# A change to a kernel

A Trainium2 kernel in raw Bass. Each change is traced through the code before it is run; then its result is given, and at the end why.

## The inputs

From the reference program:

~~~python
D_MODEL = 1024
BATCH = 1
SEQ = 256
DEPTH = 2
GRID_W = 64
WIN_H_MAX = 8
WIN_W = 16
COL_BLOCK = 16
COL_SLAB = 32
NA_HEADS = 8
NA_HEAD_DIM = 64
NA_WIDTH = NA_HEADS * NA_HEAD_DIM
GLA_HEADS = 4
GLA_DK = 64
GLA_DV = 128
GLA_QK_WIDTH = GLA_HEADS * GLA_DK
GLA_V_WIDTH = GLA_HEADS * GLA_DV
GLA_GATE_RANK = 16
GLA_TAU = 16.0
GLA_CHUNK = 64
MIX_WIDTH = NA_WIDTH + GLA_V_WIDTH
IN_SPLITS = (NA_WIDTH, NA_WIDTH, NA_WIDTH,
             GLA_QK_WIDTH, GLA_QK_WIDTH,
             GLA_V_WIDTH, GLA_V_WIDTH,
             GLA_GATE_RANK, GLA_GATE_RANK)
IN_WIDTH = sum(IN_SPLITS)
D_FF = 2816
EPS = 1e-6
NEG_INF = -1e30
D_MIX = D_MODEL
HEAD_DIM = 64
FOX_WIDTH = D_MIX // 4
DIL_WIDTH = D_MIX // 4
HGRN_WIDTH = D_MIX // 2
FOX_HEADS = FOX_WIDTH // HEAD_DIM
DIL_HEADS = DIL_WIDTH // HEAD_DIM
HGRN_EXPAND = 128
HGRN_HEADS = HGRN_WIDTH // HGRN_EXPAND
HGRN_VDIM = HGRN_WIDTH // HGRN_HEADS
HGRN_FDIM = HGRN_HEADS * HGRN_EXPAND
HGRN_CHUNK = 64
Q_BLOCK = 128
def setup_inputs(seed=0):
    out = dict(first_inputs(seed))
    for name, value in second_inputs(seed + 1).items():
        if name != "x":
            out[name + "_2"] = value
    return out
def setup_inputs(seed=0):
    import zlib
    import numpy as np
    out = dict(_drawn_inputs(seed))
    spreads = {}
    factors = {'ffn1_norm': 3.252,
     'na_gain': 2.78,
     'b_gate_f': 3.546,
     'b_gate_b': 3.711,
     'gla_gain': 5.325,
     'ffn2_norm': 5.462,
     'ffn1_norm_2': 4.959,
     'mix_norm_2': 3.894,
     'hgrn_lower_bounds_2': 33.114,
     'hgrn_out_norm_2': 27.297,
     'ffn2_norm_2': 5.774,
     'final_norm_2': 8.327}
    for name, (base, spread) in spreads.items():
        noise = np.random.default_rng([zlib.crc32(name.encode()), seed]).standard_normal(out[name].shape)
        drawn = base * np.exp(spread * noise) if base else spread * noise
        out[name] = jnp.asarray(drawn.astype(out[name].dtype))
    for name, factor in factors.items():
        out[name] = (out[name] * factor).astype(out[name].dtype)
    return out
~~~

## The kernel

This version passes the check below. Parts that the changes do not touch are left out, as marked.

~~~python
import numpy as np
import concourse.bass as bass
from concourse import mybir
from contextlib import ExitStack
F32 = mybir.dt.float32
F32R = mybir.dt.float32r
BF16 = mybir.dt.bfloat16
I32 = mybir.dt.int32
U8 = mybir.dt.uint8
ALU = mybir.AluOpType
ACT = mybir.ActivationFunctionType
AX = mybir.AxisListType
P = 128
T = 256
D = 1024
KC = D // P
FF = 2816
GROUPS = FF // 256
LAYERS = 2
# ... lines 20 to 28 left out
MASKED = [32, 16, 8, 4, 2, 1]
SPAN_AFTER = [{i + 2: i for i in range(9)}, {i + 5: i for i in range(9)}]
ITEM_AFTER = [{i + 4: i for i in range(8)}, {6: 0, 7: 1, 8: 2, 10: 3, 11: 4, 12: 5, 13: 6, 14: 7}]
TURN_AFTER = [{i + 1: n for i, n in items.items()} for items in ITEM_AFTER]
# ... lines 33 to 46 stand in the diff
    else:
        base = {"fq": 0, "fk": 256, "fv": 512, "dq": 772, "dk": 1028, "dv": 1284,
                "hq": 1540, "hf": 2052, "hi": 2564, "hg": 3076}
    return base[name[:2]] + (256 * int(name[2]) if name[2:] in ("0", "1") else 0)
# ... lines 51 to 53 left out
def build(nc, stream, xt, params, final_gain, code_w, gate_w, forget_w, rpb,
          lower, positions, forget_bias, c_square, c_level, c_col, c_att, c_freq, c_sel, c_reset, out):
    ctx = ExitStack()
    with ctx:
        def sb(name, shape, dt=F32):
            return ctx.enter_context(nc.sbuf_tensor(name, shape, dt))
        def sem(name):
            return ctx.enter_context(nc.semaphore(name))
        raw = [sb(f"raw{s}", [P, UNIT]) for s in range(RAW)]
        w_hi = [sb(f"w_hi{s}", [P, UNIT], F32R) for s in range(SLOTS)]
        w_lo = [sb(f"w_lo{s}", [P, UNIT], F32R) for s in range(SLOTS)]
        x = sb("x", [P, 2, D])
        h = sb("h", [P, KC, T])
        h_hi = sb("h_hi", [P, KC, T], F32R)
        h_lo = sb("h_lo", [P, KC, T], F32R)
        scratch = sb("scratch", [P, 2, 512])
        gate_s, act = [scratch[:, i, :].rearrange("p (t n) -> p t n", t=2) for i in range(2)]
        act_hi = [sb(f"act_hi{i}", [P, 2, T], F32R) for i in range(2)]
        act_lo = [sb(f"act_lo{i}", [P, 2, T], F32R) for i in range(2)]
# ... lines 73 to 78 stand in the diff
        square = sb("square", [P, 2, P])
        ident, ones = square[:, 0, :], square[:, 1, :]
        rot_m = sb("rot_m", [P, P])
        level = sb("level", [P, 2, len(MASKED), 64], U8)
        diag = sb("diag", [P, 64])
        reset = sb("reset", [P, T])
        cos_sin = sb("cos_sin", [P, 2, T])
        par_all = sb("par_all", [P, 2 * LAYERS, PN])
        freq = sb("freq", [P, 1])
        eps = sb("eps", [P, 1])
        lb = sb("lb", [P, LAYERS, 4])
# ... lines 90 to 110 left out
        fgain = part(0, D)
# ... lines 112 to 127 left out
        fw = part(9216 + T, KC, 4)
        fc = part(15360, 2, T)[0:4]
        sel = sb("sel", [4, 4])
        near = sb("near", [P, 2, 4, 64])
        banks = ctx.enter_context(nc.psum_tensor("bank", [P, 8, 512], F32))
        bank = [banks[:, i, :] for i in range(8)]
        PB, PD, PX = bank[0:2], bank[2:6], bank[6:8]
# ... lines 135 to 140 stand in the diff
        hi_done, lo_done, used = sem("hi_done"), sem("lo_done"), sem("used")
        x_in = [sem(f"x_in{i}") for i in range(4)]
        tile_ready, a_ready, at_ready = sem("tile_ready"), sem("a_ready"), sem("at_ready")
        ahi_ready, alo_ready = sem("ahi_ready"), sem("alo_ready")
        acc_done, x_ready, sq_done, ms_ready, rms_ready = sem("acc_done"), sem("x_ready"), sem("sq_done"), sem("ms_ready"), sem("rms_ready")
        xt_ready, hhi_ready, hlo_ready = sem("xt_ready"), sem("hhi_ready"), sem("hlo_ready")
        code_split, fgain_loaded = sem("code_split"), sem("fgain_loaded")
        evicted, pair_half, pair_evicted = sem("evicted"), sem("pair_half"), sem("pair_evicted")
        rs_made, rs_ready = sem("rs_made"), sem("rs_ready")
        code_ready, code_copied, z_ready = sem("code_ready"), sem("code_copied"), sem("z_ready")
        logit_ready, softplus_ready = sem("logit_ready"), sem("softplus_ready")
        d_ready, e_ready, qks_ready, span_ready, span_copied = sem("d_ready"), sem("e_ready"), sem("qks_ready"), sem("span_ready"), sem("span_copied")
        o_ready, o_sq, o_ms, o_rs = sem("o_ready"), sem("o_sq"), sem("o_ms"), sem("o_rs")
        o_ln, o_read = sem("o_ln"), sem("o_read")
        mix_ready, mixhi_ready, mixlo_ready = sem("mix_ready"), sem("mixhi_ready"), sem("mixlo_ready")
        score_ready, max_ready, exp_ready, p_ready = sem("score_ready"), sem("max_ready"), sem("exp_ready"), sem("p_ready")
        pt_ready, pt_copied, head_ready, head_copied = sem("pt_ready"), sem("pt_copied"), sem("head_ready"), sem("head_copied")
        nsq, nms, nrs = sem("nsq"), sem("nms"), sem("nrs")
        rot_ready, rot_done, lb_step, ang_ready, trig_ready = sem("rot_ready"), sem("rot_done"), sem("lb_step"), sem("ang_ready"), sem("trig_ready")
        sig_done = sem("sig_done")
        const_set, stored, bias_masked = sem("const_set"), sem("stored"), sem("bias_masked")
        near_copied = sem("near_copied")
        gsilu, rg_done = sem("gsilu"), sem("rg_done")
        heads_done = sem("heads_done")
        z_less, z_exp = sem("z_less"), sem("z_exp")
        forget_ready, sig_ready, gate_ready = sem("forget_ready"), sem("sig_ready"), sem("gate_ready")
        sum_ready = sem("sum_ready")
        rows_ready, fox_ready = sem("rows_ready"), sem("fox_ready")
# ... lines 169 to 178 left out
        def norm_no(b, L, j):
            return 3 * (2 * b + L) + j
        def x_no(b, L, j):
            return 7 * b + 3 * L + j
        def last_row(nn):
            b, L, j = nn // 6, nn // 3 % 2, nn % 3
            return mix_use(b, L, len(MIX[b]) + UNITS_OUT - 1) if j == 1 else ffn_use(b, L, j // 2, "down", GROUPS - 1)
# ... lines 186 to 189 left out
        def mix_no(b, L, r):
            return 4 * L + r + 1 if b == 0 else 4 * LAYERS + 2 * L + r
        def ffn_no(b, L, j, g):
            return (4 * b + 2 * L + j) * GROUPS + g
        def keys(b, tile):
            return P if b == 1 and tile == 0 else T
        def layer_no(b, L):
            return 2 * b + L
# ... lines 198 to 203 stand in the diff
            else:
                engine.wait_ge(x_ready, 4 * (v - 1) + i + 1)
        def piece(a, i):
            return a[:, i % 2, (i // 2) * 512:(i // 2) * 512 + 512]
        def turn_bank(b, item):
            return PB[0] if item >= LATE_ITEM[b] else PD[2]
        def head_bank(b, item):
            return PB[1] if item >= LATE_ITEM[b] else PD[3]
        block = ctx.enter_context(nc.Block())
        @block.sync
        def _(sp):
            def load(u):
                if u >= RAW:
                    sp.wait_ge(lo_done, u - RAW + 1)
                sp.dma_start(raw[u % RAW][:, :], stream[u, :, :]).then_inc(raw_ready[u % RAW], 16)
            load(0)
            for i in range(4):
# ... lines 221 to 228 stand in the diff
        def _(pool):
            pool.memset(eps[:, :], EPS).then_inc(const_set, 1)
            pool.memset(code_hi[:, :].bitcast(F32), 0.0).then_inc(const_set, 1)
            pool.memset(code_lo[:, :].bitcast(F32), 0.0).then_inc(const_set, 1)
            n = [0]
            def const(dst, src):
                pool.dma_start(dst, src).then_inc(consts_loaded, 16)
                n[0] += 1
            pool.wait_ge(raw_ready[RAW - 1], 16)
            const(rot_m[:, :], c_square[:, 2, :])
# ... lines 239 to 244 left out
            pool.wait_ge(consts_loaded, 16 * N_CONSTS)
            pool.tensor_copy(level[:, :, :, :].rearrange("p a b c -> p (a b c)"), level_int.bitcast(I32)).then_inc(level_ready, 1)
            for L in range(LAYERS):
# ... lines 248 to 251 left out
                for qr in range(2):
                    for hd in range(8):
                        src = bass.AP(tensor=rpb.tensor, offset=rpb.offset + (L * 8 + hd) * 465 + (5 - qr) * 31 - 48,
                                      ap=[[1, 64], [31, 6], [1, 64]])
                        pool.dma_start(bias_t[64 * qr:64 * qr + 64, hd, :, :], src).then_inc(bias_loaded, 16)
                pool.wait_ge(bias_loaded, 256 * L + 256)
                for hd in range(8):
                    one = bias_t[:, hd, :, :]
                    pool.tensor_tensor(one, one, col_mask[:, None, :].to_broadcast((P, 6, 64)), ALU.add).then_inc(bias_masked, 1)
            pool.wait_ge(heads_done, LAYERS)
            pool.dma_start(fgain, bass.AP(tensor=final_gain.tensor, offset=0, ap=[[0, P], [1, D]])).then_inc(fgain_loaded, 16)
            pool.dma_start(att_mask, c_att).then_inc(mask2_loaded, 16)
            for L in range(LAYERS):
                pool.wait_ge(heads_done, L + LAYERS)
                pool.dma_start(fw[:, :, :], forget_w[L, :, :, :]).then_inc(small_loaded, 16)
                pool.dma_start(fbias[:, :], forget_bias[L, :, :]).then_inc(small_loaded, 16)
            pool.wait_ge(heads_done, 2 * LAYERS)
            pool.dma_start(fgain, bass.AP(tensor=final_gain.tensor, offset=D, ap=[[0, P], [1, D]])).then_inc(fgain_loaded, 16)
        @block.tensor
        def _(pe):
# ... lines 272 to 279 left out
            def column_unit(dst, u, between=None):
# ... lines 281 to 288 left out
                last.then_inc(used, 1)
# ... lines 290 to 295 left out
            def row(u, i, kk, a_hi, a_lo, start, stop):
                t, half = i % 2, i // 2
                tok = slice(t * P, (t + 1) * P)
                return wide(PD[i][:, :], a_hi[:, kk, tok], a_lo[:, kk, tok], slice(kk * D + half * 512, kk * D + half * 512 + 512), u, start, stop)
            def row_unit(u, a_hi, a_lo, first, between={}):
                ready(u)
                for kk in range(2):
                    for i in range(4):
                        last = row(u, i, kk, a_hi, a_lo, first and kk == 0, False)
                        if (kk, i) == (1, 3):
                            last.then_inc(used, 1)
                        if (kk, i) in between:
                            between[kk, i]()
            def turn(nn, source, half, t):
                for c in range(4):
                    k = 4 * half + c
                    last = nc.tensor.transpose(XB[k // 2][:, (k % 2) * T + t * P:(k % 2) * T + (t + 1) * P],
                                               source[:, t, k * P:(k + 1) * P], ident)
                    if t == 1 and c % 2:
# ... lines 315 to 321 stand in the diff
                    if following is not None and i == 2:
                        v = following
                        wait_x(pe, v, 1)
                        turn(nn + 1, x, 0, 0)
                        turn(nn + 1, x, 0, 1)
                if following is not None:
                    wait_x(pe, following, 2)
                    turn(nn + 1, x, 1, 0)
            def enter(v):
# ... lines 331 to 336 stand in the diff
                def front(banks, g):
                    u = ffn_use(b, L, j, "front", g)
                    ready(u)
                    if g >= 2:
                        pe.wait_ge(a_ready, 2 * ffn_no(b, L, j, g))
                    for kk in range(4):
                        if g == 0 and kk % 2 == 0:
                            pe.wait_ge(hlo_ready, 4 * nn + kk // 2 + 1)
# ... lines 345 to 351 stand in the diff
                    u = ffn_use(b, L, j, "back", g)
                    ready(u)
                    for t in range(2):
                        for kk in range(4):
                            if g == 0 and t == 0 and kk % 2 == 0:
                                pe.wait_ge(hlo_ready, 4 * nn + 2 + kk // 2 + 1)
                            last = gate_up(banks, u, t, kk, kk + 4)
                        last.then_inc((tile_ready, used)[t], 1)
# ... lines 360 to 370 left out
                front(PD, 0)
                back(PD, 0)
                for g in range(1, GROUPS):
                    front(PB, g)
                    turn_act(g - 1)
# ... lines 376 to 382 stand in the diff
            def near_place(hd, n):
                return slice(64 * (n % 2), 64 * (n % 2) + 64), hd % 2, 64 * (2 * (n // 2) + hd // 2)
            def far_place(b, j, hd):
                return (hd % 2, P * (2 * j + hd // 2)) if b == 0 else (0, P * hd)
            def span_step(b, L, t):
# ... lines 388 to 392 left out
                src = (qk1, qk2)[b] if kind == "diag" else (qks1, qks2)[b]
                if kind == 128:
                    for j in range(2 - b):
                        for hd in range(4):
                            rows, ch = head_rows(b, hd)
                            o, at = far_place(b, j, hd)
                            last = mm(PD[o][:, at:at + P], src[rows, 1, ch, j * P:(j + 1) * P], src[rows, 0, ch, (1 - j) * P:(2 - j) * P],
                                      start=True, stop=True)
                else:
                    for pair in range(2):
                        for n2 in range(2):
                            for n in ((2 * n2, 2 * n2 + 1) if b == 0 or kind != 64 else (2 * n2,)):
                                for hd in (2 * pair, 2 * pair + 1):
                                    rows, ch = head_rows(b, hd)
                                    half, o, at = near_place(hd, n)
# ... lines 408 to 411 left out
            def recurrence_out(b, L):
# ... lines 413 to 415 left out
                for hd in range(4):
                    o = (PD, PB)[b][hd // 2]
                    at = (hd % 2) * T
# ... lines 419 to 484 left out
            def entry_unit(b, L):
                nn, v, u = norm_no(b, L, 1), x_no(b, L, 1), mix_use(b, L, 0)
# ... lines 487 to 508 left out
                last.then_inc(used, 1)
# ... lines 510 to 518 left out
            def pair_unit(b, L, i):
# ... lines 520 to 531 left out
                last.then_inc(used, 1)
# ... lines 533 to 561 left out
            def mixing(b, L):
# ... lines 563 to 576 left out
                for r in range(UNITS_OUT):
# ... lines 578 to 590 left out
                            between[1, 1] = lambda: transposes(b, L, 7)
                        row_unit(u, act_hi[r % 2], act_lo[r % 2], r == 0, between)
                        slot(b, L, nunits + r)
                    else:
# ... lines 595 to 601 stand in the diff
                    ffn(b, L, 1)
        @block.scalar
        def _(act):
            fn = nc.scalar.activation
            def split(u):
                if u >= ALL_UNITS:
                    return
                act.wait_ge(raw_ready[u % RAW], 16 * (u // RAW) + 16)
                if u >= SLOTS:
                    act.wait_ge(used, u - SLOTS + 1)
                fn(w_hi[u % SLOTS][:, :], raw[u % RAW][:, :], ACT.Copy).then_inc(hi_done, 1)
            def table(n):
                act.add_instruction(mybir.InstLoadActFuncSet(name=nc.get_next_instruction_name(), act_func_set_id=n, ins=[], outs=[]))
            def squares(v, pieces):
                for i in pieces:
                    wait_x(act, v, i)
                    fn(h[:, 2 * i:2 * i + 2, :].rearrange("p a b -> p (a b)"), piece(x, i), ACT.Square, scale=1.0 / 32, accum_out=ssq[:, i // 2, i % 2:i % 2 + 1])
                if 3 in pieces:
                    act.drain().then_inc(sq_done, 1)
            def turned_hi(b, L, j, pieces):
                nn = norm_no(b, L, j)
                for i in pieces:
# ... lines 624 to 636 stand in the diff
                act.drain()
                return fn(dst, dst, ACT.Exp, scale=-0.5)
            def ffn(b, L, j):
                v = x_no(b, L, 2 * j)
                def use_of(kind, g):
                    return ffn_use(b, L, j, kind, g)
                def gates(g):
                    for t in range(2):
                        if t == 0:
                            act.wait_ge(tile_ready, ffn_no(b, L, j, g) + 1)
                        else:
                            act.wait_ge(used, use_of("back", g) + 1)
                        src = (PD if g == 0 else PB)[t][:, 0:256]
                        fn(gate_s[:, t, :], src, ACT.Sigmoid, scale=rms[:, t:t + 1]).then_inc(sig_done, 1)
# ... lines 651 to 664 stand in the diff
                split(use_of("back", 0) + SLOTS)
                for g in range(1, GROUPS):
                    act_high(g - 1)
                    split(use_of("front", g) + SLOTS)
                    gates(g)
                    split(use_of("back", g) + SLOTS)
# ... lines 671 to 675 left out
                    if j == 0 and g == CODES_AT:
                        act.wait_ge(small_loaded, 32 * (layer_no(b, L) + 1))
                        w = (cw, fw)[b].rearrange("p k c -> p (k c)")
                        fn(code_hi[:, 0:w.shape[1]], w, ACT.Copy).then_inc(code_split, 1)
                    split(use_of("down", g - 1) + SLOTS)
            def evict_pair(b, L, i):
                dst = rv if MIX[b][i][:2] in ("gv", "hi") else av
                for t in range(2):
                    if t == 0:
                        act.wait_ge(pair_half, (pair_no(b, L, i, 0) + 1) // 2)
                    else:
                        act.wait_ge(used, mix_use(b, L, i) + 1)
                    fn(dst[:, t, :], PB[t][:, :], ACT.Copy, scale=rms[:, t:t + 1]).then_inc(pair_evicted, 1)
# ... lines 689 to 693 left out
            def softplus(t, z, no):
# ... lines 695 to 699 left out
                fn(t, t, ACT.Ln, bias=1.0).then_inc(softplus_ready, 1)
            def span_exp(b, L, t):
                act.wait_ge(d_ready, (len(STEPS) - 1) * layer_no(b, L) + t)
                fn(dec[:, :, :], dec[:, :, :], ACT.Exp, scale=(1 / 16, 1.0)[b]).then_inc(e_ready, 1)
            def span_copy(b, L, t):
                assert STEPS[t] == 64
                act.wait_ge(span_ready, len(STEPS) * layer_no(b, L) + t + 1)
                for n in range(2 - b):
                    rows = slice(64 * n, 64 * n + 64)
                    for o in range(2):
                        base = decay_A[rows, 0, o, 64 - 64 * n:T]
                        dst = bass.AP(tensor=base.tensor, offset=base.offset, ap=[base.ap[0], [4 * T + P, 2], [2 * T, 2], [1, 64]])
                        ins = fn(dst, PD[o][rows, 0:T].rearrange("p (j h t) -> p j h t", j=2, h=2), ACT.Copy)
                ins.then_inc(span_copied, 1)
            def near_copy(b, L):
                act.wait_ge(span_copied, len(STEPS) * layer_no(b, L) + 7)
                for n in range(2):
# ... lines 717 to 719 left out
                    ins = fn(dst, near[rows, :, :, :], ACT.Copy)
                ins.then_inc(near_copied, 1)
            def recurrence_squares(b, L):
                act.wait_ge(o_ready, layer_no(b, L) + 1)
                for i in range(2):
                    ins = fn(dec[:, 2 * i:2 * i + 2, :].rearrange("p a b -> p (a b)"), (PD, PB)[b][i][:, :], ACT.Square)
                ins.then_inc(o_sq, 1)
            def recurrence_rs(b, L):
                act.wait_ge(o_ms, layer_no(b, L) + 1)
                for i in range(2):
# ... lines 730 to 734 left out
                    fn(cum[:, 2 * i:2 * i + 2, :], cum[:, 2 * i:2 * i + 2, :], ACT.Exp, scale=-0.5).then_inc(o_rs, 1)
            def mixing(b, L):
                lno = layer_no(b, L)
                nn = norm_no(b, L, 1)
# ... lines 739 to 747 left out
                fn(rs[:, :], PD[3][:, 0:T], ACT.Copy).then_inc(rs_ready, 1)
                if b == 1:
                    softplus(scratch[0:4, 0, 0:T], fc[:, 0, :], LAYERS + 2 * L)
                def softmax(i):
# ... lines 752 to 754 left out
                    for e in range(2):
                        fn(scratch[:, i % 2, e * T:e * T + n], scratch[:, i % 2, e * T:e * T + n], ACT.Exp,
                           bias=stat[:, i % 2, e:e + 1], scale=-1.0, accum_out=stat[:, i % 2, 2 + e:3 + e])
                    act.drain().then_inc(exp_ready, 1)
                def normalise(i):
                    act.wait_ge(sum_ready, ACT_ITEMS * lno + i + 1)
                    for e in range(2):
                        sc = scratch[:, i % 2, e * T:e * T + keys(b, i % 2)]
                        ins = fn(sc, sc, ACT.Copy, scale=stat[:, i % 2, 2 + e:3 + e])
                    ins.then_inc(p_ready, 1)
                def copy_pt(i):
# ... lines 766 to 769 left out
                    dst, src = (a.rearrange("p (e k) -> p e k", e=2)[:, :, 0:keys(b, i % 2)] for a in (pT[:, i % 2, :], turn_bank(b, i)[:, :]))
                    fn(dst, src, ACT.Copy).then_inc(pt_copied, 1)
                def copy_head(i):
# ... lines 773 to 776 left out
                    if b == 0:
                        rev = bass.AP(tensor=dst.tensor, offset=dst.offset + 63, ap=[dst.ap[0], [64, 2], [-1, 64]])
                        fn(rev, head_bank(b, i)[:, 0:P].rearrange("p (r c) -> p r c", c=64), ACT.Copy).then_inc(head_copied, 1)
                    else:
                        fn(dst, head_bank(b, i)[:, 0:P], ACT.Copy).then_inc(head_copied, 1)
                def split_mixed(r):
# ... lines 783 to 786 left out
                    if r >= 2:
                        act.wait_ge(used, mix_use(b, L, nunits + r - 2) + 1)
                    pair = ROWS[b][r]
                    fn(act_hi[r % 2][:, :, :], h[:, 2 * pair:2 * pair + 2, :], ACT.Copy).then_inc(mixhi_ready, 1)
                def half_sigmoid(i):
                    half = i - (nunits - 2 if b == 0 else 10)
# ... lines 793 to 797 left out
                for i in range(nunits + UNITS_OUT - 1):
# ... lines 799 to 834 left out
                    if b == 1 and i == 3:
# ... lines 836 to 838 left out
                        fn(qks2[:, 0, :, :], qks2[:, 0, :, :], ACT.Ln, bias=1.0).then_inc(rg_done, 1)
                        act.wait_ge(z_less, L + 1)
                        fn(qk2[:, 1, :, :], qk2[:, 1, :, :], ACT.Exp).then_inc(z_exp, 1)
# ... lines 842 to 846 left out
                    if b == 0 and r == 0:
                        act.drain()
                        fn(na_sq[:, 3, :], h[:, 3, :], ACT.Square).then_inc(nsq, 1)
# ... lines 850 to 862 left out
                        span_exp(b, L, t + 2)
                    if b == 0 and i == nunits - 1:
                        split_mixed(1)
                    if b == 1 and r == 1:
# ... lines 867 to 878 stand in the diff
                    act.wait_ge(ang_ready, 1)
                    fn(cos_sin[:, :, :], cos_sin[:, :, :], ACT.Sin).then_inc(trig_ready, 1)
                    table(EXP_LN_SET)
                    fn(lbt[:, 0:2, :], lbt[:, 0:2, :], ACT.Exp).then_inc(lb_step, 1)
                else:
                    table(EXP_LN_SET)
                    act.wait_ge(lb_step, 3)
                    fn(lb_all[:, :, 0, :], lb_all[:, :, 0, :], ACT.Ln, scale=2.0 ** 40)
                    fn(lb_all[:, :, 1, :], lb_all[:, :, 2, :], ACT.Ln).then_inc(lb_step, 1)
                table(SIGMOID_SET)
            act.wait_ge(const_set, 3)
            act.wait_ge(first_loaded, 16 * N_FIRST)
            split(0)
            for b in range(2):
                for L in range(LAYERS):
# ... lines 894 to 901 stand in the diff
            tt, ts, stt = v.tensor_tensor, v.tensor_scalar, v.scalar_tensor_tensor
            def wide(ap, *shape):
                return ap.to_broadcast(shape)
            def split(u):
                if u >= ALL_UNITS:
                    return
                dve.wait_ge(hi_done, u + 1)
                tt(w_lo[u % SLOTS][:, :], raw[u % RAW][:, :], w_hi[u % SLOTS][:, :].bitcast(F32), ALU.subtract).then_inc(lo_done, 1)
            def update(nn, scale, pieces):
                for i in pieces:
                    if i == 3:
                        dve.wait_ge(used, last_row(nn) + 1)
                    else:
                        dve.wait_ge(acc_done, 3 * nn + i + 1)
                    stt(piece(x, i), PD[i][:, :], scale, piece(x, i), ALU.mult, ALU.add).then_inc(x_ready, 1)
            def turned_lo(b, L, j, pieces):
                nn = norm_no(b, L, j)
                for i in pieces:
# ... lines 920 to 926 stand in the diff
                dve.wait_ge(sq_done, n + 1)
                tt(msum[:, :], ssq[:, 0, :], ssq[:, 1, :], ALU.add).then_inc(ms_ready, 1)
            def ffn(b, L, j):
                nn = norm_no(b, L, 2 * j)
                v = x_no(b, L, 2 * j)
                def use_of(kind, g):
                    return ffn_use(b, L, j, kind, g)
                def gated(g):
                    no = ffn_no(b, L, j, g)
                    banks = PD if g == 0 else PB
                    for t in range(2):
                        dve.wait_ge(sig_done, 2 * no + t + 1)
                        stt(gate_s[:, t, :], banks[t][:, 0:256], rms[:, t:t + 1], gate_s[:, t, :], ALU.mult, ALU.mult)
                        dve.drain()
                        if no and t == 0:
                            dve.wait_ge(at_ready, no)
                        stt(act[:, t, :], banks[t][:, 256:512], rms[:, t:t + 1], gate_s[:, t, :], ALU.mult, ALU.mult).then_inc(a_ready, 1)
                def act_low(g):
# ... lines 945 to 963 stand in the diff
                split(use_of("back", 0) + SLOTS)
                for g in range(1, GROUPS):
                    act_low(g - 1)
                    split(use_of("front", g) + SLOTS)
                    gated(g)
                    if g == GROUPS - 1:
                        split(use_of("back", g) + SLOTS)
                        act_low(g)
                    else:
                        split(use_of("back", g) + SLOTS)
                    if (b, L, j, g) in DVE_TABLES_AT:
                        tables(DVE_TABLES_AT[b, L, j, g])
                    if j == 0 and g == CODES_AT:
# ... lines 977 to 979 left out
                        tt(code_lo[:, 0:n], w, code_hi[:, 0:n].bitcast(F32), ALU.subtract).then_inc(code_split, 1)
# ... lines 981 to 992 left out
            def span_decay(b, L, t):
# ... lines 994 to 997 left out
                if m <= 32:
# ... lines 999 to 1001 left out
                    ins = less(halves(fk, m)[0], ref, lo)
                    if b == 0:
# ... lines 1004 to 1006 left out
                        ins = less(halves(fk, m)[1], up, ref)
                elif m == 64:
                    for a in range(2):
                        v.tensor_copy(chunk(fq, 2 * a + 1), chunk(fx, 2 * a + 1))
                        ins = less(chunk(fk, 2 * a), ft[:, :, 2 * a:2 * a + 1], chunk(fx, 2 * a))
                        if b == 0:
                            less(chunk(fq, 2 * a), bt[:, :, 2 * a:2 * a + 1], chunk(bx, 2 * a))
                            ins = v.tensor_copy(chunk(fk, 2 * a + 1), chunk(bx, 2 * a + 1))
                else:
                    def add(dst, a, r):
# ... lines 1017 to 1020 left out
                    ins = less(chunk(fk, 0), ft[:, :, 4:5], chunk(fx, 0))
                    if b == 0:
# ... lines 1023 to 1025 left out
                        ins = add(chunk(fk, 3), chunk(bx, 3), bt[:, :, 2:3])
                ins.then_inc(d_ready, 1)
            def span_scale(b, L, t):
# ... lines 1029 to 1032 left out
                if b == 0:
                    tt(qks1.rearrange("p a b t -> p (a b t)"), qk1.rearrange("p a b t -> p (a b t)"),
                       dec[:, :, :].rearrange("p a t -> p (a t)"), ALU.mult).then_inc(qks_ready, 1)
# ... lines 1036 to 1040 left out
            def span_copy(b, L, t):
# ... lines 1042 to 1045 left out
                if kind == 128:
                    if b == 0:
                        for o in range(2):
                            base = decay_A[:, 0, o, P:T]
                            dst = bass.AP(tensor=base.tensor, offset=base.offset, ap=[base.ap[0], [4 * T - P, 2], [2 * T, 2], [1, P]])
                            ins = v.tensor_copy(dst, PD[o][:, :].rearrange("p (j h t) -> p j h t", j=2, h=2))
                    else:
                        ins = v.tensor_copy(decay_A[:, 0, :, P:T], PD[0][:, :].rearrange("p (h t) -> p h t", h=4))
# ... lines 1054 to 1056 left out
                src = PS[:, :, 0:T].rearrange("p o (n t) -> p o n t", t=64)
                if kind == "diag":
                    ins = tt(dst, src, wide(diag[:, None, None, :], P, 2, 4, 64), ALU.mult)
                else:
                    ins = v.copy_predicated(dst, wide(level[:, b, MASKED.index(kind), None, None, :], P, 2, 4, 64), src)
# ... lines 1062 to 1108 left out
            def evict(b, L, i):
                name = MIX[b][i]
                kind, half = name[:2], int(name[2]) if len(name) > 2 else 0
                dve.wait_ge(used, mix_use(b, L, i) + 1)
                src = banks[:, 3:5, 0:T] if i == 0 else PB[i % 2][:, :].rearrange("p (c t) -> p c t", c=2)
                pair = slice(2 * half, 2 * half + 2)
                if kind == "nq":
                    for c in range(2):
                        dst = aq[:, 2 * half + c, :]
                        rev = bass.AP(tensor=dst.tensor, offset=dst.offset + 63, ap=[dst.ap[0], [64, 4], [-1, 64]])
                        ins = stt(rev, src[:, c, :].rearrange("p (r c) -> p r c", c=64), 0.125, rs[:, :].rearrange("p (r c) -> p r c", c=64),
# ... lines 1120 to 1166 left out
            def scaled(b, L, k):
                for hd in (2 * k, 2 * k + 1):
                    src = (PD, PB)[b][hd // 2][:, (hd % 2) * T:(hd % 2 + 1) * T]
                    ins = stt(h[:, 4 + hd, :], src, gain(b, L, "rgain", hd), (cum, rg)[b][:, hd, :], ALU.mult, ALU.mult)
# ... lines 1171 to 1183 left out
            def mixing(b, L):
# ... lines 1185 to 1207 left out
                def masked(i):
# ... lines 1209 to 1215 left out
                    for e in range(2):
# ... lines 1217 to 1222 left out
                        ins = v.tensor_tensor_reduce(sc[:, e, 0:n], PX[e][:, 0:n], extra, -1.0, 3e38, ALU.add, ALU.min,
                                                     stat[:, i % 2, e:e + 1])
                    ins.then_inc(max_ready, 1)
                def normalise(i):
# ... lines 1227 to 1233 left out
                    for e in range(2):
                        sc = scratch[:, i % 2, e * T:e * T + keys(b, i % 2)]
                        ins = ts(sc, sc, stat[:, i % 2, 2 + e:3 + e], None, ALU.mult)
                    ins.then_inc(p_ready, 1)
# ... lines 1238 to 1240 left out
                for i in range((0, 5)[b], nunits + UNITS_OUT - 2):
# ... lines 1242 to 1310 left out
                    if b == 0 and r == 1:
                        dve.wait_ge(nrs, L + 1)
                        for k in range(2):
                            for c in range(2 * k, 2 * k + 2):
                                ins = stt(h[:, c, :], h[:, c, :], gain(b, L, "ogain", c), rs[:, :], ALU.mult, ALU.mult)
                            ins.then_inc(mix_ready, 1)
                        mixed_lo(b, L, 2)
                    if r == 1:
                        mixed_lo(b, L, 3)
                        dve.drain().then_inc(heads_done, 1)
                    if late and i != RECURRENCE_AFTER[b]:
                        split(mix_use(b, L, i + 3))
# ... lines 1323 to 1328 stand in the diff
                    dve.drain()
                    ts(turns, ang, 1.0 / (2 * np.pi), None, ALU.mult)
                    dve.drain()
                    ts(turns, turns, ROUND, None, ALU.add)
# ... lines 1333 to 1335 left out
                    for part_of in TWO_PI:
                        stt(ang, turns, -part_of, ang, ALU.mult, ALU.add)
# ... lines 1338 to 1346 left out
                    tt(lbt[:, 0:2, :], lb[:, :, :], wide(lbt[:, 2:3, :], P, 2, 4), ALU.subtract).then_inc(lb_step, 1)
                    for i, a in enumerate((posf, ang)):
                        ins = ts(cos_sin[:, i, :], a, PI_IN, -PI_IN, ALU.min, ALU.max)
                    ins.then_inc(ang_ready, 1)
                elif step == 1:
# ... lines 1352 to 1358 left out
                    tt(lbt[:, 2, :], lbt[:, 0, :], lbt[:, 1, :], ALU.add)
                    dve.drain()
                    tt(lb[:, 0, :], lbt[:, 0, :], lbt[:, 0, :], ALU.subtract)
                    tt(lb[:, 1, :], lbt[:, 2, :], lbt[:, 0, :], ALU.subtract)
                    dve.drain()
                    ts(lb[:, :, :], lb[:, :, :], 0.0, 1.0 - 1e-6, ALU.max, ALU.min)
                    dve.drain()
                    ts(lb_all[:, :, 2, :], lb[:, :, :], -1.0, 1.0, ALU.mult, ALU.add)
                    ts(lb_all[:, :, 0, :], lb[:, :, :], 1e-30, None, ALU.max).then_inc(lb_step, 1)
# ... lines 1368 to 1373 stand in the diff
            tt(diag[:, :], ident[:, 0:64], ident[:, 64:P], ALU.add)
            split(0)
            for b in range(2):
                for L in range(LAYERS):
# ... lines 1378 to 1392 stand in the diff
DVE_TABLES_AT = {(0, 0, 0, 1): 0, (0, 0, 0, 4): 1, (0, 0, 0, 7): 2}
ACT_TABLES_AT = {(0, 0, 0, 2): 0, (0, 0, 0, 5): 1}
ROUND = 1.5 * 2.0 ** 23
TWO_PI = [6.28125, 0.0019350051879882812, float(2 * np.pi - 6.28125 - 0.0019350051879882812)]
PI_IN = float(np.nextafter(np.float32(np.pi), np.float32(0)))
# ... lines 1398 to 1425 left out
    for at, tile, n in ((P, 0, P), (2 * P, 1, T)):
# ... lines 1427 to 1446 left out
        for L in range(LAYERS):
# ... lines 1448 to 1472 left out
def kernel(**inputs):
# ... lines 1474 to 1476 left out
    def per_part(v):
        return v.reshape(-1, P).T
# ... lines 1479 to 1482 left out
    for b, tail in enumerate(("", "_2")):
        for L in range(LAYERS):
            cols = [per_part(i[n + tail][L]) for n in ("ffn1_norm", "mix_norm", "ffn2_norm")]
            if b == 0:
# ... lines 1487 to 1493 stand in the diff
    arrays["code_w"] = np.ascontiguousarray(np.stack([column_layout(i["w_in"][L], CODE_COL, 32) for L in range(LAYERS)]))
    gate_w = np.zeros((LAYERS, 32, 512), np.float32)
    gate_w[:, 0:16, 0:256] = i["w_gate_f"]
    gate_w[:, 16:32, 256:512] = i["w_gate_b"]
    arrays["gate_w"] = gate_w
    arrays["forget_w"] = np.ascontiguousarray(np.stack([column_layout(i["w_in_2"][L], FORGET_COL, 4) for L in range(LAYERS)]))
    arrays["rpb"] = np.ascontiguousarray(i["na_rpb"].reshape(-1))
    arrays["lower"] = np.ascontiguousarray(np.stack([per_part(i["hgrn_lower_bounds_2"][L]) for L in range(LAYERS)], 1))
# ... lines 1502 to 1510 left out
~~~

## The check

Each version is built for the chip and then run in the instruction-level simulator with its race detector on. The run must end, and the outputs must be finite and agree with the reference within bounds. A version can fail by a data race, a semaphore race, a deadlock, NaN or inf, wrong values, a read of memory that it has not written, or a refusal by the build. The simulator fills memory that was never written with NaN and refuses most reads of bytes that still belong to an earlier tile. The race detector takes semaphore waits and drains, with what follows from them, as order. Queue order serves between TensorE's matmuls and transposes, except in the row-tile case below; on another engine it does not order a compute instruction's write after an earlier compute instruction's read, whatever the distance. It also counts as data races, when nothing orders them, two engines on one PSUM bank and 32-partition quadrant, reads included; two matmuls from different row tiles of one tiling mode into one bank and quadrant; and two Pool instructions in which different Q7 cores both read or both write the same 16 partitions, the cores being counted from each operand's start partition. A wait on an engine's compute instruction covers its earlier compute instructions. Most reads of SBUF or PSUM bytes last written under another tensor's name are refused, padding included.

## Change 1, to the kernel above

~~~diff
--- before.py
+++ after.py
@@ -33,14 +33,15 @@
 ROTATE_AFTER = 9
 RECURRENCE_AFTER = [10, 13]
 UNITS_OUT = 4
+LAST_ORDER = (0, 2, 1, 3)
 ROWS = [[2, 3, 0, 1], [0, 2, 3, 1]]
 LATE_ITEM = [7, 6]
 ACT_ITEMS = 6
 FFN_UNITS = 3 * GROUPS
 LAYER_UNITS = [2 * FFN_UNITS + len(m) + UNITS_OUT for m in MIX]
 ALL_UNITS = LAYERS * sum(LAYER_UNITS)
-PCOLS = {"ffn1": (0, 8), "mix": (8, 8), "ffn2": (16, 8), "ogain": (24, 4), "rgain": (28, 4), "bias": (32, 4)}
-PN = 36
+PCOLS = {"ffn1": (0, 8), "mix": (8, 8), "ffn2": (16, 8), "ogain": (24, 4), "rgain": (28, 4), "bias": (32, 4), "final": (36, 8)}
+PN = 44
 def col_source(b, name):
     if b == 0:
         base = {"nq": 0, "nk": 512, "nv": 1024, "gq": 1536, "gk": 1792, "gv": 2048, "gr": 2560}
@@ -73,6 +74,8 @@
         code_hi = sb("code_hi", [P, CODE_PAD], F32R)
         code_lo = sb("code_lo", [P, CODE_PAD], F32R)
         rms = sb("rms", [P, 2])
+        rms_final = sb("rms_final", [P, 2])
+        entry_gain = sb("entry_gain", [P, KC])
         ssq = sb("ssq", [P, 2, 2])
         msum = sb("msum", [P, 2])
         rs = sb("rs", [P, T])
@@ -135,6 +138,8 @@
         PS = banks[:, 2:4, :]
         XB, PT = bank[0:2] + bank[6:8], bank[6]
         first_loaded, level_ready = sem("first_loaded"), sem("level_ready")
+        table_loaded = sem("table_loaded")
+        y_ready = sem("y_ready")
         consts_loaded, small_loaded, bias_loaded = sem("consts_loaded"), sem("small_loaded"), sem("bias_loaded")
         mask2_loaded = sem("mask2_loaded")
         raw_ready = [sem(f"raw_ready{s}") for s in range(RAW)]
@@ -198,6 +203,10 @@
         def gain(b, L, col, k):
             at = PCOLS[col][0] + k
             return par_all[:, 2 * b + L, at:at + 1]
+        def turn_gain(b, L, j, k):
+            if (b, L, j) == (1, 0, 0):
+                return entry_gain[:, k:k + 1]
+            return gain(b, L, ("ffn1", "mix", "ffn2")[j], k)
         def wait_x(engine, v, i):
             if v == 0:
                 engine.wait_ge(x_in[i], 16)
@@ -221,8 +230,8 @@
                 sp.dma_start(piece(x, i), piece(xt, i)).then_inc(x_in[i], 16)
             for u in range(1, ALL_UNITS):
                 load(u)
-            for i in range(4):
-                wait_x(sp, 14, i)
+            for at, i in enumerate(LAST_ORDER):
+                sp.wait_ge(y_ready, at + 1)
                 sp.dma_start(piece(out, i), piece(x, i)).then_inc(stored, 16)
             sp.wait_ge(stored, 64)
         @block.gpsimd
@@ -315,7 +324,7 @@
                         last.then_inc(xt_ready, 1)
             def last_row_unit(u, a_hi, a_lo, nn, following):
                 ready(u)
-                for i in range(4):
+                for i in LAST_ORDER if u == ALL_UNITS - 1 else range(4):
                     for kk in range(2):
                         last = row(u, i, kk, a_hi, a_lo, False, kk == 1)
                     last.then_inc(used if i == 3 else acc_done, 1)
@@ -331,6 +340,8 @@
                 for i in range(3):
                     wait_x(pe, v, i)
                     turn(None, x, i // 2, i % 2)
+                for _ in range(16):
+                    nc.tensor.transpose(PD[3][:, 0:P], ident, ident)
             def ffn(b, L, j):
                 nn = norm_no(b, L, 2 * j)
                 v = x_no(b, L, 2 * j)
@@ -345,7 +356,7 @@
                         for t in range(2):
                             last = gate_up(banks, u, t, kk, kk)
                         if g == 0 and kk == 0:
-                            wait_x(pe, v, 3)
+                            wait_x(pe, v - (v == x_no(1, 0, 0)), 3)
                             turn(nn, x, 1, 1)
                     last.then_inc(used, 1)
                 def back(banks, g):
@@ -376,7 +387,7 @@
                     back(PB, g)
                     down(g - 1, {(0, 3): lambda: turn_act(GROUPS - 1)} if g == GROUPS - 1 else {})
                 pe.wait_ge(alo_ready, ffn_no(b, L, j, GROUPS - 1) + 1)
-                following = x_no(b, L, 1) if j == 0 else x_no(b, L, 3) if L + 1 < LAYERS else None
+                following = x_no(b, L, 1) if j == 0 else x_no(b, L, 3) if (b, L) != (1, LAYERS - 1) else None
                 last_row_unit(ffn_use(b, L, j, "down", GROUPS - 1), act_hi[(GROUPS - 1) % 2], act_lo[(GROUPS - 1) % 2], nn, following)
             def head_rows(b, hd):
                 return (slice(64 * (hd % 2), 64 * (hd % 2) + 64), hd // 2) if b == 0 else (slice(0, P), hd)
@@ -595,7 +606,8 @@
                         last_row_unit(u, act_hi[r % 2], act_lo[r % 2], norm_no(b, L, 1), x_no(b, L, 2))
             pe.wait_ge(first_loaded, 16 * N_FIRST)
             for b in range(2):
-                enter(x_no(b, 0, 0))
+                if b == 0:
+                    enter(x_no(b, 0, 0))
                 for L in range(LAYERS):
                     ffn(b, L, 0)
                     mixing(b, L)
@@ -624,13 +636,17 @@
                     act.wait_ge(xt_ready, 4 * nn + i + 1)
                     for c in range(2):
                         k = 2 * i + c
-                        ins = fn(h_hi[:, k, :], XB[i][:, c * T:(c + 1) * T], ACT.Copy, scale=gain(b, L, ("ffn1", "mix", "ffn2")[j], k))
+                        ins = fn(h_hi[:, k, :], XB[i][:, c * T:(c + 1) * T], ACT.Copy, scale=turn_gain(b, L, j, k))
                     ins.then_inc(hhi_ready, 1)
-            def root(n):
+            def root(n, dst=rms):
                 act.wait_ge(ms_ready, n + 1)
-                fn(rms[:, :], msum[:, :], ACT.Ln, bias=eps[:, :])
+                fn(dst[:, :], msum[:, :], ACT.Ln, bias=eps[:, :])
                 act.drain()
-                fn(rms[:, :], rms[:, :], ACT.Exp, scale=-0.5)
+                fn(dst[:, :], dst[:, :], ACT.Exp, scale=-0.5)
+                if n == x_no(1, 0, 0):
+                    act.drain()
+                    for t in range(2):
+                        fn(rms[:, t:t + 1], rms[:, t:t + 1], ACT.Copy, scale=rms_final[:, t:t + 1])
                 act.drain().then_inc(rms_ready, 1)
             def rsqrt(dst, src, scale):
                 fn(dst, src, ACT.Ln, bias=eps[:, :], scale=scale)
@@ -651,14 +667,20 @@
                 def act_high(g):
                     act.wait_ge(at_ready, ffn_no(b, L, j, g) + 1)
                     fn(act_hi[g % 2][:, :, :].rearrange("p a b -> p (a b)"), PT[:, :], ACT.Copy).then_inc(ahi_ready, 1)
-                squares(v, [0, 1])
+                entry = (b, L, j) == (1, 0, 0)
+                squares(v - entry, [0, 1])
                 turned_hi(b, L, 2 * j, [0, 1])
-                squares(v, [2, 3])
+                squares(v - entry, [2, 3])
                 turned_hi(b, L, 2 * j, [2, 3])
+                if entry:
+                    root(v - 1, rms_final)
+                    split(use_of("front", 1))
+                    squares(v, [0, 1, 2, 3])
                 if (b, L, j) == (0, 0, 0):
                     split(use_of("back", 0))
                 root(x_no(b, L, 2 * j))
-                split(use_of("front", 1))
+                if not entry:
+                    split(use_of("front", 1))
                 table(SIGMOID_SET)
                 split(use_of("front", 0) + SLOTS)
                 gates(0)
@@ -867,12 +889,15 @@
                         split_mixed(3)
                     if late:
                         split(mix_use(b, L, i + 3))
-            first = [(square[:, :, :], c_square[:, 0:2, :]), (par_all[:, :, :], params), (freq[:, :], c_freq), (lb[:, :, :], lower),
+            first = [(square[:, :, :], c_square[:, 0:2, :]), (par_all[:, :, :], params)]
+            later = [(freq[:, :], c_freq), (lb[:, :, :], lower),
                      (cos_sin[:, 0, :].bitcast(I32), bass.AP(tensor=positions.tensor, offset=0, ap=[[0, P], [1, T]]))]
-            assert len(first) == N_FIRST
+            assert len(first) == N_FIRST and len(later) == N_TABLES
             for dst, src in first:
                 act.dma_start(dst, src).then_inc(first_loaded, 16)
             table(EXP_LN_SET)
+            for dst, src in later:
+                act.dma_start(dst, src).then_inc(table_loaded, 16)
             def tables(step):
                 if step == 0:
                     table(SIN_SET)
@@ -894,8 +919,18 @@
                     ffn(b, L, 0)
                     mixing(b, L)
                     ffn(b, L, 1)
-                squares(x_no(b, LAYERS, 0), [0, 1, 2, 3])
-                root(x_no(b, LAYERS, 0))
+            n = x_no(1, LAYERS, 0)
+            for at, i in enumerate(LAST_ORDER):
+                wait_x(act, n, at)
+                fn(h[:, 2 * i:2 * i + 2, :].rearrange("p a b -> p (a b)"), piece(x, i), ACT.Square, scale=1.0 / 32, accum_out=ssq[:, i // 2, i % 2:i % 2 + 1])
+                if at % 2:
+                    t = i % 2
+                    act.drain().then_inc(sq_done, 1)
+                    act.wait_ge(ms_ready, n + t + 1)
+                    fn(rms[:, t:t + 1], msum[:, t:t + 1], ACT.Ln, bias=eps[:, :])
+                    act.drain()
+                    fn(rms[:, t:t + 1], rms[:, t:t + 1], ACT.Exp, scale=-0.5)
+                    act.drain().then_inc(rms_ready, 1)
         @block.vector
         def _(dve):
             v = nc.vector
@@ -920,7 +955,7 @@
                     dve.wait_ge(hhi_ready, 4 * nn + i + 1)
                     for c in range(2):
                         k = 2 * i + c
-                        ins = stt(h_lo[:, k, :], XB[i][:, c * T:(c + 1) * T], gain(b, L, ("ffn1", "mix", "ffn2")[j], k),
+                        ins = stt(h_lo[:, k, :], XB[i][:, c * T:(c + 1) * T], turn_gain(b, L, j, k),
                                   h_hi[:, k, :].bitcast(F32), ALU.mult, ALU.subtract)
                     ins.then_inc(hlo_ready, 1)
             def mean_square(n):
@@ -945,19 +980,30 @@
                     dve.wait_ge(ahi_ready, ffn_no(b, L, j, g) + 1)
                     hi, lo = (a[g % 2][:, :, :].rearrange("p a b -> p (a b)") for a in (act_hi, act_lo))
                     tt(lo, PT[:, :], hi.bitcast(F32), ALU.subtract).then_inc(alo_ready, 1)
-                if v > 0 and not (L == 0 and j == 0):
+                entry = (b, L, j) == (1, 0, 0)
+                if v > 0:
                     update(nn - 1, (0.5, 1.0)[j], [0, 1, 2])
                     turned_lo(b, L, 2 * j, [0])
                     update(nn - 1, (0.5, 1.0)[j], [3])
                     turned_lo(b, L, 2 * j, [1])
+                    if entry:
+                        mean_square(v - 1)
                     split(use_of("back", 0))
                     turned_lo(b, L, 2 * j, [2, 3])
+                    if entry:
+                        dve.wait_ge(fgain_loaded, 16)
+                        dve.wait_ge(rms_ready, v)
+                        for i in range(4):
+                            stt(piece(x, i), piece(x, i), rms_final[:, i % 2:i % 2 + 1], fgain[:, (i // 2) * 512:(i // 2) * 512 + 512],
+                                ALU.mult, ALU.mult).then_inc(x_ready, 1)
+                        split(use_of("front", 1))
                     mean_square(v)
                 else:
                     turned_lo(b, L, 2 * j, [0, 1, 2, 3])
                     mean_square(v)
                     split(use_of("back", 0))
-                split(use_of("front", 1))
+                if not entry:
+                    split(use_of("front", 1))
                 split(use_of("front", 0) + SLOTS)
                 dve.wait_ge(rms_ready, v + 1)
                 gated(0)
@@ -1323,6 +1369,7 @@
             def tables(step):
                 if step == 0:
                     posf, ang, turns = aq[:, 0, :], aq[:, 1, :], aq[:, 2, :]
+                    dve.wait_ge(table_loaded, 16 * N_TABLES)
                     v.tensor_copy(posf, cos_sin[:, 0, :].bitcast(I32))
                     dve.drain()
                     ts(ang, posf, freq[:, :], None, ALU.mult)
@@ -1368,6 +1415,7 @@
                 else:
                     dve.wait_ge(lb_step, 4)
                     dve.wait_ge(trig_ready, 1)
+                    tt(entry_gain[:, :], par_all[:, LAYERS, PCOLS["ffn1"][0]:PCOLS["ffn1"][0] + KC], par_all[:, 0, PCOLS["final"][0]:PCOLS["final"][0] + KC], ALU.mult)
                     ts(lb_all[:, :, 0, :], lb_all[:, :, 0, :], float(40 * np.log(2.0)), None, ALU.subtract)
                     dve.drain()
             dve.wait_ge(first_loaded, 16 * N_FIRST)
@@ -1378,15 +1426,28 @@
                     ffn(b, L, 0)
                     mixing(b, L)
                     ffn(b, L, 1)
-                nn, n = norm_no(b, LAYERS, 0), x_no(b, LAYERS, 0)
-                update(nn - 1, 0.5, [0, 1, 2, 3])
-                mean_square(n)
-                dve.wait_ge(fgain_loaded, 16 * b + 16)
-                dve.wait_ge(rms_ready, n + 1)
-                for i in range(4):
-                    stt(piece(x, i), piece(x, i), rms[:, i % 2:i % 2 + 1], fgain[:, (i // 2) * 512:(i // 2) * 512 + 512], ALU.mult, ALU.mult)\
-                        .then_inc(x_ready, 1)
-N_FIRST, N_CONSTS = 5, 5
+            nn, n = norm_no(1, LAYERS, 0), x_no(1, LAYERS, 0)
+            dve.wait_ge(fgain_loaded, 32)
+            def last_update(at):
+                i = LAST_ORDER[at]
+                if at == 3:
+                    dve.wait_ge(used, last_row(nn - 1) + 1)
+                else:
+                    dve.wait_ge(acc_done, 3 * (nn - 1) + at + 1)
+                stt(piece(x, i), PD[i][:, :], 0.5, piece(x, i), ALU.mult, ALU.add).then_inc(x_ready, 1)
+            def last_norm(t):
+                dve.wait_ge(sq_done, n + t + 1)
+                tt(msum[:, t:t + 1], ssq[:, 0, t:t + 1], ssq[:, 1, t:t + 1], ALU.add).then_inc(ms_ready, 1)
+                dve.wait_ge(rms_ready, n + t + 1)
+                for half in range(2):
+                    i = 2 * half + t
+                    stt(piece(x, i), piece(x, i), rms[:, t:t + 1], fgain[:, half * 512:half * 512 + 512], ALU.mult, ALU.mult).then_inc(y_ready, 1)
+            for at in range(3):
+                last_update(at)
+            last_norm(0)
+            last_update(3)
+            last_norm(1)
+N_FIRST, N_TABLES, N_CONSTS = 2, 3, 5
 SIN_SET = 9
 CODE_PAD = 32 * (KC - 1) + P
 CODES_AT = 8
@@ -1487,7 +1548,8 @@
                 cols += [per_part(i["na_gain"][L])] + [per_part(i["gla_gain"][L])] * 4
                 cols += [per_part(i["b_gate_f"][L]), per_part(i["b_gate_b"][L])]
             else:
-                cols += [per_part(i["hgrn_out_norm_2"][L])] * 2 + [per_part(i["hgrn_out_norm_2"][L])]
+                cols += [per_part(i["hgrn_out_norm_2"][L])] * 3
+            cols += [per_part(i["final_norm" + tail])]
             pars.append(np.concatenate(cols, 1))
     arrays["params"] = np.ascontiguousarray(np.stack(pars, 1))
     arrays["final_gain"] = np.ascontiguousarray(np.stack([i["final_norm"], i["final_norm_2"]]))
~~~

### Trace

1. Hunks in order.
- Constants: `LAST_ORDER = (0, 2, 1, 3)`; `PCOLS` gains "final" (36, 8); `PN` 36 to 44.
- New SBUF `rms_final` [P,2] and `entry_gain` [P,8]; new semaphores `table_loaded`, `y_ready`.
- `turn_gain` picks `entry_gain` for (1,0,0).
- SP stores wait `y_ready`, in `LAST_ORDER`.
- PE: the last unit's order; 16 transposes into `PD[3]` (bank 5); front waits x version 6 at block 1; `following` now exists at the end of block 0; `enter` runs for b == 0 only.
- ACT: `turned_hi` gain, `root(n, dst)`, the entry path, startup DMAs split 2 + 3, a new tail.
- DVE: `turned_lo` gain, the entry path, table wait, `entry_gain` product, a new tail.
- Host: parameter columns.

2. Parameter widths. For b = 0: 24 columns of norms, 4 of `na_gain`, 4 of `gla_gain` (128/128 each), and 2 + 2 of bias make 36; `final_norm` adds 8, so 44. For b = 1 the list `* 3` equals the old `* 2` plus one, so 36 stays and 8 follow. "final" at (36, 8) matches. `par_all[:, LAYERS, ...]` is index 2 = 2*1+0, the ffn1 gain of block 1; `par_all[:, 0, final]` is block 0's final gain. The SBUF growth is 128 + 8 + 32 bytes per partition before padding; the total cannot be formed from the printed lines.

3. Startup. `first_loaded` now reaches 32 = 16*N_FIRST after square and `par_all`. Do any early readers need freq, lb or positions? The printed readers are in DVE `tables(0)`, behind `dve.wait_ge(table_loaded, 16 * N_TABLES)` = 48, three DMAs. ACT touches `cos_sin` only after `ang_ready` and `lbt` after DVE's work. The ident that the warm transposes read is in the first two DMAs, and PE waits for 32. Some table lines are left out, but they lie behind the same wait.

4. Warm transposes: fp32 ident into bank 5, SBUF operands, full array, same form as `turn`. Nobody else touches bank 5 then; later PE writes to it follow in queue order, which serves on TensorE.

5. `entry_gain`: written in DVE `tables(2)`, at (0,0,0,7), followed by `dve.drain()`. ACT's first read is at (1,0,0), after waits on later DVE increments such as `x_ready` 21. Both readers use it as a [P,1] scalar. It is written before any read.

6. Numbers at the entry: v = x_no(1,0,0) = 7, nn = 6. PE at the end of block 0: nn = 5, `following` = x_no(0,1,3) = 6, so it waits `x_ready` 22 and 23 and turns three quarters. In front(0) it waits version 7-1 = 6, piece 3, `x_ready` 24, and turns the last quarter. `xt_ready` still gains four for norm 6. The banks XB (0, 1, 6, 7) are refilled after `alo_ready` of group 10, the route that the L = 0 to L = 1 step already takes.

7. DVE at the entry: update(5, 0.5, [0,1,2]) gives `x_ready` 21..23, `turned_lo([0])`, update piece 3 gives 24, `turned_lo([1])`, `mean_square(6)` waits `sq_done` 7. ACT: squares(6,[0,1]), `turned_hi([0,1])`, squares(6,[2,3]) whose drain makes `sq_done` 7, then `turned_hi([2,3])`. Is there a cycle? `sq_done` 7 needs only x pieces and `turned_hi([0,1])`, whose quarters PE turns in the last row unit, before any new split. DVE then splits back 0 and goes on. PE needs the front 0 weights for the last quarter. The splits of fronts ahead are issued in the previous ffn; some of those lines are left out, but the order of calls there is unaltered. No cycle appears.

8. In-place normalisation of x at the entry. Writer: DVE `stt(piece(x, i), ...)` after `dve.wait_ge(rms_ready, v)` = 7. Could PE or ACT still read version 6? ACT raises `rms_ready` to 7 in `root(6, rms_final)`, after `turned_hi([2,3])` waited `xt_ready` 28, so all PE turns are done, and after its own squares, drained. DVE's own piece 3 came before ACT's wait on 24. All four overlaps are ordered by `rms_ready`. `fgain` holds the first gain: Pool sends it after `heads_done` 2, `fgain_loaded` 16; the second load waits `heads_done` 4, which DVE raises far after these reads.

9. Second statistic. `x_ready` goes to 25..28; ACT squares(7) waits for them. Overwriting `ssq`: DVE read it before `ms_ready` 7, which `root(6)` waited for. DVE's `mean_square(7)` rewrites `msum` after `rms_ready` 7, so ACT's read is over. `root(7)` waits `ms_ready` 8, does Ln, drain, Exp, drain, then scales `rms` by `rms_final` per column and drains into `rms_ready` 8; DVE waits v+1 = 8. ACT's `split(front 1)` is issued before squares(7), and DVE's after its normalisation, so DVE's `hi_done` wait is served. That split needs `used` >= u - SLOTS + 1; if the depth is three, this is the finished last unit of block 0.

10. The algebra: h = x6 * g_final * g_ffn1, and the outputs of gate and up are scaled by rms6*rms7. x7 = x6*rms6*g_final, normalised by rms7*g_ffn1: equal. The residual adds onto x7. The other ffns never take this branch, as n == 7 only there.

11. The tail. n = x_no(1,2,0) = 13, nn = 12. Versions 1..12 make `x_ready` 48, so updates give 49..52, and ACT waits 4*12+at+1. PE's last unit ends PD banks in the order 0, 2, 1, 3; `acc_done` 34, 35, 36 go to 0, 2, 1 and `used` to 3, as `last_update(at)` expects. Thirteen earlier `sq_done`, `ms_ready` and `rms_ready` increments (versions 0..12) precede 14 and 15. First trip: ACT squares 0 and 2, drains, `sq_done` 14; DVE, after three updates, writes `msum[:, 0]`, `ms_ready` 14; ACT makes `rms[:, 0]`, `rms_ready` 14; DVE scales pieces 0 and 2. Second trip: 1 and 3 with 15. DVE's wait for 14 needs no later update, so no cycle.

12. Overlaps in the tail. While DVE writes pieces 0 and 2, ACT can square piece 1, and the second trip uses other columns of `ssq`, `msum`, `rms`. Old DVE reads of `rms` precede `ms_ready` 14. DVE reads bank PD[1] while PE writes PD[3]: separate banks, as the Trainium skill's PSUM page asks. SP waits `y_ready` 1..4 for pieces 0, 2, 1, 3, exactly the order of `last_norm`; `stored` ends at 64. The tail's `dve.wait_ge(fgain_loaded, 32)` needs `heads_done` 4, raised in block 1's mixing.

13. Activation tables: `root` at entry needs Ln and Exp just after an ffn; the removed code ran `root` at that same place, and the load itself is in left-out lines. The ScalarE page of the Trainium skill gives Copy and scale pointers as ordinary.

14. Weighing. No fault remains in the printed lines. The riskiest new access is the in-place rewrite of x at block 1's entry while PE and ACT read version 6; `dve.wait_ge(rms_ready, v)`, behind ACT's `xt_ready` 28 wait, closes it. Left over are the SBUF total and unseen lines. The forecast is a pass.

Verdict before the run: it passes the check (chance of passing: 86 in 100).

### Result

The version passed the check. It also gave the right result on a Trainium2 chip.

## Why change 1 passed

A near version failed with a data race:

~~~text
RaceCondition: Single-core race (core 0)
READ(x) without proper synchronization with prior op WRITE(x) which is DVE instruction #1531, but this READ is only synchronized with DVE instructions through #1529.
Prior Instruction I-17671 : DVE TensorScalarPtr wait:S[used]>=332 out=[dt.float32@x_set+1536:[[2048, 128], [1, 512]]] in=[dt.float32@bank_set+2560:[[4096, 128], [1, 512]], 0.5, dt.float32@x_set+1536:[[2048, 128], [1, 512]]] op0=AluOpType.mult reverse0=False op1=AluOpType.add reverse1=False apply_transpose=False is_tensor_scalar_addr=False is_scalar_tensor_tensor=True is_tensor_tensor_scan=False negate_second_output=False  update:S[x_ready]++1
[cut]
~~~

From that version to this one:

~~~diff
--- before.py
+++ after.py
@@ -140,4 +140,5 @@
         first_loaded, level_ready = sem("first_loaded"), sem("level_ready")
         table_loaded = sem("table_loaded")
+        y_ready = sem("y_ready")
         consts_loaded, small_loaded, bias_loaded = sem("consts_loaded"), sem("small_loaded"), sem("bias_loaded")
         mask2_loaded = sem("mask2_loaded")
@@ -231,5 +232,5 @@
                 load(u)
             for at, i in enumerate(LAST_ORDER):
-                sp.wait_ge(x_ready, 4 * 12 + 3 + 1 + at + at // 2)
+                sp.wait_ge(y_ready, at + 1)
                 sp.dma_start(piece(out, i), piece(x, i)).then_inc(stored, 16)
             sp.wait_ge(stored, 64)
@@ -1441,5 +1442,5 @@
                 for half in range(2):
                     i = 2 * half + t
-                    stt(piece(x, i), piece(x, i), rms[:, t:t + 1], fgain[:, half * 512:half * 512 + 512], ALU.mult, ALU.mult).then_inc(x_ready, 1)
+                    stt(piece(x, i), piece(x, i), rms[:, t:t + 1], fgain[:, half * 512:half * 512 + 512], ALU.mult, ALU.mult).then_inc(y_ready, 1)
             for at in range(3):
                 last_update(at)
~~~

The easiest place to break is the tail. DVE issues updates of pieces 0, 2, 1, then `last_norm(0)`, and only then `last_update(3)`. ACT's `wait_x(act, n, at)` asks `x_ready` for 49, 50, 51, 52, so the fourth increment past 48 must be the update of piece 3. It is, because the norm multiplies end with `.then_inc(y_ready, 1)` and leave `x_ready` to updates alone.

In the near version those multiplies raised `x_ready`. The two of `last_norm(0)` made 52 and 53, the update made 54, and `last_norm(1)` made 55 and 56. SP's `4 * 12 + 3 + 1 + at + at // 2` gives 52, 53, 55, 56, which allows for this; ACT's wait stayed at 52, which the first multiply already meets.

The message fits. The prior write at `x_set+1536` from `bank_set+2560` is piece 3 from `PD[3]`, DVE #1531; the read is synchronized only through #1529, two instructions earlier, hence the first multiply. The message is cut before the reader, which is likely ACT's Square of piece 3, as SP's store of that piece waits for 56.

The deciding rule is in the code and the message: a wait covers the increments up to its count, not the write that was meant.

The trace in hindsight. The forecast was right. Step 11 decided it: "updates give 49..52, and ACT waits 4*12+at+1" is the match that the near version breaks, and step 12 matches `y_ready` 1..4 to pieces 0, 2, 1, 3.

The final weighing put the greatest risk at block 1's entry rewrite; the near version broke in the tail, which step 11 had closed by count. Step 9 rested on a guess ("if the depth is three"), and steps 2, 3, 7 and 13 partly on left-out lines; step 6 leaned on the L = 0 to L = 1 route. The pass settles the SBUF total and, for the simulator, the split order, and the chip run gave the right result.

To carry over. When a change reorders increments of a shared counting semaphore or adds a second kind of producer to it, recount every engine's wait on it, not only the one rewritten, and check which write each value stands for.
